# A change to a kernel

A Trainium2 kernel in raw Bass. Each change is traced through the code before it is run; then its result is given, and at the end why.

## The inputs

From the reference program:

~~~python
D_MODEL = 1024
BATCH = 1
SEQ = 1024
DEPTH = 2
N_HEADS = 8
HEAD_DIM = 64
ATT_WIDTH = N_HEADS * HEAD_DIM
POOL_GROUPS = 4
POOL_WIDTH = D_MODEL - ATT_WIDTH
POOL_GROUP_DIM = POOL_WIDTH // POOL_GROUPS
POOL_WINDOWS = (2, 4, 8, 16)
MIX_WIDTH = ATT_WIDTH + POOL_WIDTH
IN_WIDTH = 3 * ATT_WIDTH + POOL_WIDTH
DILATED_BRANCHES = ((128, 1), (512, 4), (2048, 16))
ROT_DIM = HEAD_DIM // 4
ROPE_THETA = 500000.0
N_EXPERT_GROUPS = 4
EXPERTS_PER_GROUP = 4
N_EXPERTS = N_EXPERT_GROUPS * EXPERTS_PER_GROUP
TOP_K_IN_GROUP = 2
D_EXPERT = D_MODEL // 4
RMS_EPS = 1e-6
NEG_INF = -1e30
kernel_name = "hybrid_dilated_attn_pool_hiermoe"
_drawn_inputs = setup_inputs
def setup_inputs(seed: int = 0) -> dict:
    key = jax.random.key(seed)
    ks = jax.random.split(key, 16)
    f32 = jnp.float32
    nrm = lambda k, shape: jax.random.normal(k, shape, dtype=f32)
    return {
        "x": nrm(ks[0], (BATCH, SEQ, D_MODEL)),
        "norm1_gain": 1.0 + 0.02 * nrm(ks[1], (DEPTH, D_MODEL)),
        "w_in": nrm(ks[2], (DEPTH, D_MODEL, IN_WIDTH)) * D_MODEL ** -0.5,
        "q_norm_gain": 1.0 + 0.02 * nrm(ks[3], (DEPTH, HEAD_DIM)),
        "k_norm_gain": 1.0 + 0.02 * nrm(ks[4], (DEPTH, HEAD_DIM)),
        "w_pool": nrm(ks[5], (DEPTH, POOL_GROUPS, POOL_GROUP_DIM, POOL_GROUP_DIM)) * POOL_GROUP_DIM ** -0.5,
        "pool_scale": 1.0 + 0.02 * nrm(ks[6], (DEPTH, POOL_WIDTH)),
        "w_out": nrm(ks[7], (DEPTH, MIX_WIDTH, D_MODEL)) * MIX_WIDTH ** -0.5,
        "norm2_gain": 1.0 + 0.02 * nrm(ks[8], (DEPTH, D_MODEL)),
        "w_group": nrm(ks[9], (DEPTH, D_MODEL, N_EXPERT_GROUPS)) * D_MODEL ** -0.5,
        "b_group": 0.01 * nrm(ks[10], (DEPTH, N_EXPERT_GROUPS)),
        "w_router": nrm(ks[11], (DEPTH, D_MODEL, N_EXPERTS)) * D_MODEL ** -0.5,
        "b_router": 0.01 * nrm(ks[12], (DEPTH, N_EXPERTS)),
        "w_gate": nrm(ks[13], (DEPTH, N_EXPERTS, D_MODEL, D_EXPERT)) * D_MODEL ** -0.5,
        "w_up": nrm(ks[14], (DEPTH, N_EXPERTS, D_MODEL, D_EXPERT)) * D_MODEL ** -0.5,
        "w_down": nrm(ks[15], (DEPTH, N_EXPERTS, D_EXPERT, D_MODEL)) * D_EXPERT ** -0.5,
    }
def setup_inputs(seed=0):
    import zlib
    import numpy as np
    out = dict(_drawn_inputs(seed))
    spreads = {}
    factors = {'q_norm_gain': 6.743, 'k_norm_gain': 8.0, 'b_group': 2.873, 'b_router': 4.261}
    for name, (base, spread) in spreads.items():
        noise = np.random.default_rng([zlib.crc32(name.encode()), seed]).standard_normal(out[name].shape)
        drawn = base * np.exp(spread * noise) if base else spread * noise
        out[name] = __import__('jax').numpy.asarray(drawn.astype(out[name].dtype))
    for name, factor in factors.items():
        out[name] = (out[name] * factor).astype(out[name].dtype)
    return out
~~~

## The kernel

This version passes the check below. Parts that the changes do not touch are left out, as marked.

~~~python
import math
from contextlib import ExitStack
import numpy as np
import concourse.bass as bass
from concourse import mybir
P = 128
DEPTH, SEQ, D = 2, 1024, 1024
HEADS, HD = 8, 64
ATT = HEADS * HD
NG, GD = 4, 128
POOL_WINDOWS = (2, 4, 8, 16)
BRANCHES = ((128, 1), (512, 4), (2048, 16))
# ... lines 13 to 17 left out
T = SEQ // P
K = D // P
PAIRS = HEADS // 2
BLOCKS = (2 * SEQ - NE) // P + NE
# ... lines 22 to 43 left out
BIAS = BLOCKS
# ... lines 45 to 70 left out
def trunk(nc, x, norm1_gain, w_in, q_norm_gain, k_norm_gain, w_pool, pool_scale, w_out,
# ... lines 72 to 75 left out
    ds = bass.ds
    ctx = ExitStack()
    with ctx:
        def sb(name, shape, dt=f32):
            return ctx.enter_context(nc.sbuf_tensor(name, shape, dt))
        def sem(name):
            return ctx.enter_context(nc.semaphore(name))
# ... lines 83 to 85 left out
        xr = sb("x_res", [P, T, D])
# ... lines 87 to 102 left out
        A = sb("arena", [P, 8192])
# ... lines 104 to 109 left out
        st = sb("st", [P, 160])
# ... lines 111 to 114 left out
        ps = ctx.enter_context(nc.psum_tensor("ps", [P, 8, 512], f32))
# ... lines 116 to 144 left out
        xs = A[:, 0:D]
        sqz = A[:, 1024:1536].rearrange("p (h c) -> p h c", c=HD)
# ... lines 147 to 150 left out
        u_nat = A[:, 7168:7680].rearrange("p (g c) -> p g c", g=NG)
# ... lines 152 to 171 left out
        gain2_row = A[:, 0:D]
        experts = big[:, :]
        def raw_gu(e, h):
            return experts[:, ds(((e + 2) % SLOTS) * E_ALL + AT_E + h * HALF_GU, HALF_GU)]
        sg, act = A[:, 7904:8160], A[:, 4352:4608]
        aT = A[:, 4608:4864].rearrange("p (k n) -> p k n", n=P)
        y = [xr[:, 2 + RING + i, :] for i in range(RING)]
        ident = cst[:, C_ID:C_ID + P]
        low = cst[:, C_LOW:C_LOW + P]
        ones = cst[:, C_ONE:C_ONE + P]
        desc = cst[:, C_DESC:C_DESC + 4]
# ... lines 183 to 189 stand in the diff
        win_split = sem("win_split")
        gain_in = sem("gain_in")
        z_done = sem("z_done")
        sqz_done = sem("sqz_done")
        var_ready = sem("var_ready")
        sdz = sem("sdz")
        zqk_free = sem("zqk_free")
        v_copied = sem("v_copied")
        u_copied = sem("u_copied")
        qk_ready = sem("qk_ready")
        tqk_done = sem("tqk_done")
        t_evac = sem("t_evac")
# ... lines 202 to 204 left out
        staged = sem("staged")
        s_done = sem("s_done")
        sm_ready = sem("sm_ready")
# ... lines 208 to 211 left out
        pt1_ev = sem("pt1_ev")
        pv_done = sem("pv_done")
        o_ev = sem("o_ev")
# ... lines 215 to 230 left out
        ge_exp = sem("ge_exp")
        dm_ready = sem("dm_ready")
        dm_exp = sem("dm_exp")
# ... lines 234 to 236 left out
        listed = sem("listed")
        rows_known = sem("rows_known")
# ... lines 239 to 245 stand in the diff
        xgT_ready = sem("xgT_ready")
        xg_top = sem("xg_top")
        gu_top = sem("gu_top")
# ... lines 249 to 251 left out
        silu_done = sem("silu_done")
        a_ready = sem("a_ready")
        a_t_done = sem("a_t_done")
        aT_ready = sem("aT_ready")
        dn_done = sem("dn_done")
        y0_ready = sem("y0_ready")
        y1_ready = sem("y1_ready")
        rows_t = sem("rows_t")
        rows_in = sem("rows_in")
        s_passed = sem("s_passed")
        def upto(l, per_layer, n):
            return l * per_layer + n + BIAS
# ... lines 264 to 282 left out
        class Chain:
            def __init__(self, eng, s):
                self.eng, self.s, self.n = eng, s, 0
            def link(self, ins):
                ins.then_inc(self.s, 1)
                self.n += 1
                self.eng.wait_ge(self.s, self.n)
            def restart(self):
                self.eng.sem_clear(self.s)
                self.n = 0
        def steps(eng, n, body, chain=None, ring=2, sure=0, maybe=None, begun=False):
            if not begun:
                body(0, 0, 0)
            loops = (n - 2) // ring
            for lo, hi in ((0, sure), (sure, loops)):
                if lo == hi:
                    continue
                if maybe and lo == sure:
                    body = maybe
                with eng.Fori(lo, hi) as j:
                    if chain:
                        chain.restart()
                    for i in range(1, ring + 1):
                        body(ring * j + i, i % ring, j + i // ring)
            if chain:
                chain.restart()
# ... lines 309 to 314 stand in the diff
            return (slot + 1) % RING, m + 1 if slot == RING - 1 else m
        def first(t):
            return isinstance(t, int) and t == 0
        def near_end(t, n):
            return isinstance(t, int) and t >= n - 2
        def last(t, n):
            return isinstance(t, int) and t == n - 1
# ... lines 322 to 333 left out
        for name, n in (("tmp", 512), ("tmp2", 512), ("OH1", T * NE), ("OH2", T * NE), ("off", T * NE),
# ... lines 335 to 341 left out
        ROW_PARAMS = ((norm1_gain, G1, K), (norm2_gain, G2, K), (pool_scale, PSC, NG))
        block = ctx.enter_context(nc.Block())
        @block.sync
# ... lines 345 to 351 stand in the diff
                sp.dma_start(par_rows[DEPTH * at:DEPTH * (at + n), :], src.rearrange("l (k p) -> (l k) p", p=P))\
                    .then_inc(s_rows, 16)
            def load_in(l, i, c):
                win = w_in[ds(l, 1), :, :].rearrange("a (k p) n -> p (a k) n", p=P)
# ... lines 356 to 360 left out
            for l in range(DEPTH):
                for src, at, n in ((q_norm_gain, GQK, HD), (k_norm_gain, GQK + HD, HD), (b_group, BIAS_R, EG),
                                   (b_router, BIAS_R + EG, NE)):
                    sp.dma_start(par_all[:, l, at:at + n], src[l, :].partition_broadcast(P)).then_inc(s_par, 16)
            sp.wait_ge(s_ms, 2)
            with sp.Fori(0, DEPTH) as l:
                wout = w_out[ds(l, 1), :, :].rearrange("a (k p) n -> p (a k) n", p=P)
                with sp.If(l > 0):
                    used = sp.value_load(start_i[0:1, NE:NE + 1], min_val=2 * SEQ // P, max_val=BLOCKS)
                    sp.wait_ge(s_add, upto_added(0, used))
# ... lines 371 to 377 stand in the diff
                    for t in range(2):
                        sp.wait_ge(s_again[t], l * 16)
                        sp.sem_inc(x_ready, 1)
                    for i in range(RING):
                        sp.wait_ge(s_xg[i], l * (16 * USES[i]))
                        sp.sem_inc(s_passed, 1)
                    for t in range(2, 2 + RING):
                        sp.dma_start(xr[:, t, :], out[t * P:(t + 1) * P, :]).then_inc(s_again[t], 16)
                    for t in range(2, 2 + RING):
                        sp.wait_ge(s_again[t], l * 16)
                        sp.sem_inc(x_ready, 1)
                    sp.wait_ge(s_add, upto_added(l, 0))
                    sp.sem_inc(s_passed, 1)
                    for t in range(2 + RING, T):
                        sp.dma_start(xr[:, t, :], out[t * P:(t + 1) * P, :]).then_inc(s_again[t], 16)
                    for t in range(2 + RING, T):
                        sp.wait_ge(s_again[t], l * 16)
                        sp.sem_inc(x_ready, 1)
                sp.wait_ge(pm_done, upto(l, 2 * NG, 0))
# ... lines 397 to 399 left out
                sp.wait_ge(x_ready, upto(l, T, T))
                load_in(l, 2, 1)
                sp.wait_ge(win_split, upto(l, 8, 2))
# ... lines 403 to 425 left out
                sp.wait_ge(pm_done, upto(l, 2 * NG, 2 * NG))
                sp.dma_start(gain2_row, norm2_gain[ds(l, 1), :].to_broadcast([P, D])).then_inc(s_gain2, 16)
# ... lines 428 to 441 left out
                sp.sem_inc(s_passed, 1)
                for e in range(SLOTS, NE + 2):
                    if e < NE:
                        ended = sp.value_load(start_i[0:1, e - SLOTS + 1:e - SLOTS + 2], min_val=0, max_val=BLOCKS)
                        sp.wait_ge(gu_split, upto(l, 2 * BLOCKS, 2 * ended))
                        sp.sem_inc(s_passed, 1)
# ... lines 448 to 451 left out
                    if d >= SLOTS:
                        ended = sp.value_load(start_i[0:1, d - SLOTS + 1:d - SLOTS + 2], min_val=0, max_val=BLOCKS)
                        sp.wait_ge(dn_done, upto(l, BLOCKS, ended))
                        sp.sem_inc(s_passed, 1)
# ... lines 456 to 459 left out
                with sp.If(l < DEPTH - 1):
# ... lines 461 to 467 stand in the diff
            nc.gpsimd.memset(st[:, 159:160], EPS).then_inc(s_ms, 1)
            nc.gpsimd.memset(start_i[:, :], BLOCKS).then_inc(s_ms, 1)
            pool.wait_ge(s_ms, 2)
            for s in (x_ready, pooled, wo_split):
                pool.sem_inc(s, BIAS)
            pool.wait_ge(s_x[0], 16)
            pool.sem_inc(x_ready, 1)
            pool.wait_ge(s_win[0][1], 16)
            pool.dma_start(xr[:, 1, :], x[0, P:2 * P, :]).then_inc(s_x[1], 16)
            pool.wait_ge(s_win[1][1], 16)
            for t in range(2, T):
                pool.dma_start(xr[:, t, :], x[0, t * P:(t + 1) * P, :]).then_inc(s_x[t], 16)
            for t in range(1, T):
                pool.wait_ge(s_x[t], 16)
                pool.sem_inc(x_ready, 1)
# ... lines 483 to 489 left out
            with pool.Fori(0, DEPTH) as l:
                ch.restart()
                pool.wait_ge(t_evac, upto(l, 3 * T, 3 * T))
# ... lines 493 to 495 left out
                pool.sem_inc(s_passed, 1)
# ... lines 497 to 499 left out
                def pool_group(g):
                    win = POOL_WINDOWS[g]
                    u = uT[:, g, :]
                    src, step, bufs = u, 1, [sA, sB]
                    while step < win:
# ... lines 505 to 508 left out
                        src, step = dst, 2 * step
# ... lines 510 to 517 left out
                    pool.wait_ge(pooled, upto(l, NG, g + 1))
                    pool.sem_inc(s_passed, 1)
# ... lines 520 to 526 left out
                for h in range(2):
                    pool.wait_ge(s_wout[h], (l + 1) * 16)
                    pool.sem_inc(s_passed, 1)
# ... lines 530 to 532 left out
                pool.sem_inc(s_passed, 1)
                split_out(1, K * 512 - H1, K * 512).then_inc(wo_split, 1)
                pool.wait_ge(rows_known, upto(l, 1, 1))
                for i in range(2):
                    pool.wait_ge(s_tok[i], (l + 1) * (16 * (T // 2)) + 1)
                    pool.sem_inc(s_passed, 1)
                def load_rows(j, slot, m):
                    if not first(j):
                        pool.wait_ge(xtm_done, upto(l, BLOCKS, j - RING + 1))
                        pool.wait_ge(s_xg[slot], l * (16 * USES[slot]) + 16 * m)
                        pool.sem_inc(s_passed, 1)
                    pool.indirect_dma_start(
                        out=xg[slot], out_offset=None, in_=token_rows,
# ... lines 546 to 551 stand in the diff
                    pool.sem_inc(s_passed, 1)
                    pool.indirect_dma_start(
# ... lines 554 to 556 left out
                pool.sem_inc(s_passed, 1)
                for j in range(BLOCKS):
                    load_rows(j, j % RING, j // RING)
                    if j >= AHEAD:
# ... lines 561 to 566 stand in the diff
            sc = nc.scalar
            for s in (params, q_high_in, k_high_in, win_top, gain_in, sd1, sqz_done, sdz, cat_top, v_copied, u_copied, t_evac, p_ready, pt0_ev, at_ev, sd2,
                      ge_exp, dm_exp, silu_done, aT_ready, y1_ready, xg_top, gu_top):
                a_.sem_inc(s, BIAS)
            for s in s_tok:
                a_.sem_inc(s, 1)
            for g in range(2):
                k = slice(g * K // 2, (g + 1) * K // 2)
                a_.dma_start(raw_in[0][:, k, :], w_in[0, :, 0:512].rearrange("(k p) n -> p k n", p=P)[:, k, :])\
                    .then_inc(s_win[0][g], 16)
            ch = Chain(a_, s_act)
# ... lines 578 to 586 stand in the diff
            def in_high(l, i, halves=range(2)):
                raw = raw_in[i].rearrange("p k n -> p (k n)")
                for g in halves:
                    c = slice(g * HALF_IN, (g + 1) * HALF_IN)
                    a_.wait_ge(s_win[i][g], l * 16 + 16)
                    sc.activation(w_in_hi[i % 2][:, c], raw[:, c], ACT.Copy).then_inc(win_top, 1)
            def first_gain(l):
                sc.activation(par[:, G1:G1 + K], par_flat[:, ds(l * NPAR + G1, K)], ACT.Copy).then_inc(gain_in, 1)
            square_x(0, 0, 0)
            a_.wait_ge(rows_t, 1)
            for src, at, n in ROW_PARAMS:
                sc.activation(par_all[:, :, at:at + n], ps[:, 7, DEPTH * at:DEPTH * (at + n)]
                              .rearrange("p (l n) -> p l n", l=DEPTH), ACT.Copy).then_inc(rows_in, 1)
# ... lines 600 to 604 left out
            with a_.Fori(0, DEPTH) as l:
                ch.restart()
                a_.wait_ge(x_ready, upto(l, T, 1))
                sc.activation(par[:, K:NPAR], par_flat[:, ds(l * NPAR + K, NPAR - K)], ACT.Copy).then_inc(params, 1)
                def evac_turned(h, t, n):
# ... lines 610 to 612 left out
                    sc.activation(dst, ps[:, bank, :].rearrange("p (a c) -> p a c", c=P), ACT.Copy).then_inc(t_evac, 1)
                def heads(a):
                    return slice(HD * a, HD * (a + 1)), slice(HD * (1 - a), HD * (2 - a))
                def q_top(p, a):
                    own, other = heads(a)
                    sc.activation(q_parts[a][own, :], qT[own, p, :], ACT.Copy).then_inc(q_high_in, 1)
                def k_top(p, a, c=slice(0, SEQ)):
                    own, other = heads(a)
                    sc.activation(k_high[a][own, c], kT[own, p, c], ACT.Copy).then_inc(k_high_in, 1)
                def in_act(t, par_, h):
                    n = h * T + t
# ... lines 624 to 633 stand in the diff
                    a_.wait_ge(var_ready, upto(l, 2 * T, n + 1))
                    sc.activation(st[:, 32:40], st[:, 16:24], ACT.Sqrt).then_inc(sdz, 1)
                    if not first(t):
                        evac_turned(h, t - 1, h)
                        if h:
                            evac_turned(h, t - 1, 2)
                    if h and last(t, T):
                        a_.wait_ge(t_evac, upto(l, 3 * T, 3 * T - 2))
                        k_top(0, 0, slice(0, SEQ - P))
# ... lines 643 to 655 stand in the diff
                a_.wait_ge(t_evac, upto(l, 3 * T, 3 * T - 1))
                k_top(0, 0, slice(SEQ - P, SEQ))
                evac_turned(1, T - 1, 2)
                def exp(m):
                    i, b = m % T, m % 2
                    nk = (i + 1) * P
                    a_.wait_ge(sm_ready, upto(l, ROWS_A, m + 1))
                    sc.activation(pr[m % 3][:, 0:nk], pr[m % 3][:, 0:nk], ACT.Exp, scale=-1.0,
                                  bias=st[:, 64 + m % 16:65 + m % 16],
                                  accum_out=st[:, 80 + m % 16:81 + m % 16]).then_inc(p_ready, 1)
                def att_evac(p):
                    for h in range(2):
                        a_.wait_ge(at_done, upto(l, 2 * PAIRS, p * 2 + h + 1))
                        sc.activation(attT[:, p, h * 512:(h + 1) * 512], ps[:, 4 + h, :], ACT.Copy).then_inc(at_ev, 1)
                exp(0)
                for m in range(ROWS_A):
# ... lines 672 to 678 left out
                    sc.activation(prT[b][:, 0:nb, :], ps[:, 4, 0:nb * P]
                                  .rearrange("p (a c) -> p a c", c=P), ACT.Copy).then_inc(pt0_ev, 1)
# ... lines 681 to 695 left out
                def store_tokens(t, par_):
                    a_.wait_ge(xs2_ready, upto(l, T, t + 1))
                    a_.dma_start(token_rows[ds(t * P, P), :], xs2[par_]).then_inc(s_tok[par_], 16)
                    a_.dma_start(out[ds(t * P, P), :], xr[:, t, :]).then_inc(s_base, 16)
                def cat_high(t, par_):
# ... lines 701 to 703 left out
                    sc.activation(cat_hi[par_][:, 4:8, :], poolT[:, :, ds(t * P, P)], ACT.Copy).then_inc(cat_top, 1)
                a_.wait_ge(at_ev, upto(l, 2 * PAIRS, 2 * PAIRS))
                a_.wait_ge(pv_done, upto(l, 16 * PAIRS, 16 * PAIRS))
                a_.wait_ge(poolT_ready, upto(l, 2 * NG, 2 * NG))
                cat_high(0, 0)
                def out_act(t, par_, m):
# ... lines 710 to 715 left out
                    sc.activation(st[:, 2 + par_:3 + par_], st[:, par_:par_ + 1], ACT.Sqrt,
                                      bias=eps, scale=1.0 / D).then_inc(sd2, 1)
# ... lines 718 to 720 left out
                sc.activation(R("ee"), R("ge"), ACT.Exp).then_inc(ge_exp, 1)
                a_.wait_ge(dm_ready, upto(l, 1, 1))
                sc.activation(R("e2"), R("dm"), ACT.Exp).then_inc(dm_exp, 1)
                def gu_high(raw, t, slot, h):
                    sc.activation(gu_hi[(2 * slot + h) % 3], raw, ACT.Copy).then_inc(gu_top, 1)
                def expert_of(t):
                    return a_.value_load(block_e[0:1, ds(t, 1)], min_val=0, max_val=NE - 1)
                def rows_high(t):
                    a_.wait_ge(xtm_done, upto(l, BLOCKS, t + 1))
                    sc.activation(xgT_hi, ps[:, 0:2, :].rearrange("p a (k n) -> p (a k) n", n=P), ACT.Copy)\
                        .then_inc(xg_top, 1)
                def moe_down(t, slot, m):
                    a_.wait_ge(dn_done, upto(l, BLOCKS, t + 1))
                    if not first(t):
                        a_.wait_ge(s_add, upto_added(l, t))
                        a_.sem_inc(s_passed, 1)
                    sc.activation(y[slot][:, 512:1024], ps[:, 5, :], ACT.Copy).then_inc(y1_ready, 1)
                def moe_act(t, slot, m):
                    if not last(t, BLOCKS):
                        raw = raw_gu(expert_of(t + 1), 1)
                    if not near_end(t, BLOCKS):
                        e2 = expert_of(t + 2)
                        raw2 = raw_gu(e2, 0)
                    if not last(t, BLOCKS):
# ... lines 745 to 747 left out
                    sc.activation(sg, ps[:, 2, 0:FE], ACT.Silu).then_inc(silu_done, 1)
                    if not last(t, BLOCKS):
                        a_.wait_ge(xgT_ready, upto(l, BLOCKS, t + 1))
# ... lines 751 to 754 left out
                    sc.activation(aT, ps[:, 3, 0:FE].rearrange("p (k c) -> p k c", c=P), ACT.Copy).then_inc(aT_ready, 1)
# ... lines 756 to 758 left out
                def maybe_down(t, slot, m):
                    with a_.If(used > t):
                        a_.wait_ge(silu_done, upto(l, BLOCKS, t + 1))
                        a_.wait_ge(aT_ready, upto(l, BLOCKS, t + 1))
                        if not last(t, BLOCKS):
                            a_.wait_ge(gu_split, upto(l, 2 * BLOCKS, 2 * t + (4 if near_end(t, BLOCKS) else 5)))
                            a_.wait_ge(xg_top, upto(l, BLOCKS, t + 2))
                        moe_down(t, slot, m)
# ... lines 767 to 773 stand in the diff
                        moe_act(t, slot, m)
                    with a_.Else():
                        maybe_down(t - 1, *before(slot, m))
                        a_.sem_inc(silu_done, 1)
                        a_.sem_inc(aT_ready, 1)
                        if not last(t, BLOCKS):
                            a_.sem_inc(gu_top, 1 if near_end(t, BLOCKS) else 2)
                            a_.sem_inc(xg_top, 1)
# ... lines 782 to 785 left out
                a_.sem_inc(s_passed, 1)
                used = a_.value_load(start_i[0:1, NE:NE + 1], min_val=2 * SEQ // P, max_val=BLOCKS)
                e1 = expert_of(1)
                for i in range(2):
                    a_.wait_ge(s_tok[i], (l + 1) * (16 * (T // 2)) + 1)
                    a_.sem_inc(s_passed, 1)
                a_.wait_ge(s_base, (l + 1) * (16 * T))
                a_.sem_inc(s_passed, 1)
# ... lines 794 to 797 left out
                steps(a_, BLOCKS, moe_act, ring=RING, sure=SURE, maybe=maybe_act)
                maybe_down(BLOCKS - 1, (BLOCKS - 1) % RING, (BLOCKS - 1) // RING)
# ... lines 800 to 815 stand in the diff
            ch.link(ve.memset(wr_all[:, DEPTH * K * NR:], 0.0))
            def rsqrt(ss, sd, r, tmp, scale):
                ch.link(ve.tensor_scalar(tmp, ss, scale, EPS, ALU.mult, ALU.add))
                ch.link(ve.reciprocal(r, sd))
                ch.link(ve.tensor_tensor(out=tmp, in0=tmp, in1=r, op=ALU.mult))
                ch.link(ve.tensor_tensor(out=tmp, in0=tmp, in1=r, op=ALU.mult))
                ch.link(ve.tensor_scalar(tmp, tmp, -0.5, 1.5, ALU.mult, ALU.add))
                ch.link(ve.tensor_tensor(out=r, in0=tmp, in1=r, op=ALU.mult))
            def times_gain(dst, gain, banks, waited):
                for h in range(2):
                    ins = ve.tensor_tensor(out=dst[:, 4 * h:4 * h + 4, :],
                                           in0=ps[:, banks + h, :].rearrange("p (a c) -> p a c", c=P),
                                           in1=spread(gain[:, 4 * h:4 * h + 4], P), op=ALU.mult)
# ... lines 829 to 843 stand in the diff
                for h in range(2):
                    ins = ve.tensor_tensor(out=hi[:, 4 * h:4 * h + 4, :],
                                           in0=ps[:, h, :].rearrange("p (a c) -> p a c", c=P),
                                           in1=spread(par[:, G1 + 4 * h:G1 + 4 * h + 4], P), op=ALU.mult)
                ch.link(ins)
                for k in range(K):
                    ins = ve.scalar_tensor_tensor(out=lo[:, k, :], in0=ps[:, k // 4, (k % 4) * P:(k % 4 + 1) * P],
                                                  scalar=par[:, G1 + k:G1 + k + 1], in1=hi[:, k, :].bitcast(f32),
                                                  op0=ALU.mult, op1=ALU.subtract)
                ins.then_inc(hT_ready, 1)
            def in_low(l, i, halves=range(2)):
                raw = raw_in[i].rearrange("p k n -> p (k n)")
                for g in halves:
                    c = slice(g * HALF_IN, (g + 1) * HALF_IN)
                    dve.wait_ge(win_top, upto(l, 8, 2 * i + g + 1))
                    ve.tensor_tensor(out=w_in_lo[i % 2][:, c], in0=raw[:, c],
                                     in1=w_in_hi[i % 2][:, c].bitcast(f32), op=ALU.subtract).then_inc(win_split, 1)
            def first_q_low(l):
                dve.wait_ge(q_high_in, upto(l, 2 * PAIRS, 1))
                ve.tensor_tensor(out=q_parts[0][HD:P, :], in0=qT[0:HD, 0, :],
                                 in1=q_parts[0][0:HD, :].bitcast(f32), op=ALU.subtract)
                dve.wait_ge(z_done, upto(l, 4 * T, 4 * T - 2))
                ve.memset(k_low[0][HD:P, :].bitcast(f32), 0.0)
            def in_dve(l, t, par_, h):
# ... lines 868 to 887 stand in the diff
                dve.wait_ge(sqz_done, upto(l, 2 * T, n + 1))
                ch.link(ve.tensor_reduce(st[:, 16:24], sqz, AX.X, ALU.add))
                ch.link(ve.tensor_scalar(st[:, 16:24], st[:, 16:24], 1.0 / HD, EPS, ALU.mult, ALU.add))
                dve.sem_inc(var_ready, 1)
                dve.wait_ge(sdz, upto(l, 2 * T, n + 1))
                r, tmp, var = st[:, 48:56], st[:, 96:104], st[:, 16:24]
                scale = HD ** -0.5 if h == 0 else 1.0
                ch.link(ve.reciprocal(r, st[:, 32:40]))
# ... lines 896 to 902 stand in the diff
                elif h == 1:
                    dve.wait_ge(tqk_done, upto(l, 3 * T, T - 1))
                ve.tensor_tensor(out=z, in0=ps[:, 2 + 2 * par_, :].rearrange("p (h c) -> p h c", c=HD),
                                 in1=spread(r, HD), op=ALU.mult).then_inc(zqk_free, 1)
                dve.wait_ge(zqk_free, upto(l, 2 * T, n + 1))
                g = par[:, GQK + HD * h:GQK + HD * (h + 1)].unsqueeze(1).to_broadcast([P, HEADS, HD])
                ch.link(ve.tensor_tensor(out=z, in0=z, in1=g, op=ALU.mult))
                half = ROT // 2
                def table(at, lo, n):
                    return cst[:, ds(at + lo + t * ROT, n)].unsqueeze(1).to_broadcast([P, HEADS, n])
                ve.tensor_tensor(out=rope[:, 0, :, :], in0=z[:, :, 0:ROT], in1=table(C_COS, 0, ROT), op=ALU.mult)
                ve.tensor_tensor(out=rope[:, 1, :, 0:half], in0=z[:, :, half:ROT], in1=table(C_SIN, 0, half), op=ALU.mult)
# ... lines 915 to 925 stand in the diff
            dve.wait_ge(params, upto(0, 1, 1))
            dve.wait_ge(s_cst, 16)
# ... lines 928 to 935 stand in the diff
                    ve.tensor_tensor(out=k_low[a][own, c], in0=kT[own, p, c],
                                     in1=k_high[a][own, c].bitcast(f32), op=ALU.subtract)
                def k_copy(p, a, c=slice(0, SEQ)):
                    own, other = slice(HD * a, HD * (a + 1)), slice(HD * (1 - a), HD * (2 - a))
                    return ve.tensor_copy(k_high[a][other, c], kT[own, p, c])
                def q_low(p, a, n):
                    own, other = slice(HD * a, HD * (a + 1)), slice(HD * (1 - a), HD * (2 - a))
# ... lines 943 to 948 left out
                ins.then_inc(staged, 1)
# ... lines 950 to 952 left out
                def mask(m):
# ... lines 954 to 962 left out
                    dve.sem_inc(s_passed, 1)
                    ve.tensor_tensor_reduce(
                        out=pr[m % 3][:, 0:nk], in0=ps[:, 2 * b:2 * b + 2, :].rearrange("p a c -> p (a c)")[:, 0:nk],
                        in1=cst[:, C_MASK + SEQ - nk:C_MASK + SEQ], scale=-1.0, scalar=3.0e38, op0=ALU.add,
                        op1=ALU.min, accum_out=st[:, 64 + n:65 + n]).then_inc(sm_ready, 1)
                def half_evac(m):
# ... lines 969 to 972 left out
                    ve.tensor_copy(prT[b][:, 4:i + 1, :], ps[:, 5, 0:(i - 3) * P]
                                   .rearrange("p (a c) -> p a c", c=P)).then_inc(pt1_ev, 1)
                def over_sum(hd):
# ... lines 976 to 980 left out
                    ve.tensor_tensor(out=att[:, p, :, HD * a:HD * (a + 1)],
                                     in0=ps[:, 6 + a, :].rearrange("p (t c) -> p t c", c=HD),
                                     in1=spread(r, HD), op=ALU.mult).then_inc(o_ev, 1)
# ... lines 984 to 1159 left out
                dve.sem_inc(s_passed, 1)
# ... lines 1161 to 1172 left out
                def y_evac(t, slot, m):
                    dve.wait_ge(dn_done, upto(l, BLOCKS, t + 1))
                    dve.wait_ge(y1_ready, upto(l, BLOCKS, t + 2 - RING))
# ... lines 1176 to 1183 left out
                def moe_dve(t, slot, m):
# ... lines 1185 to 1190 left out
                    dve.wait_ge(silu_done, upto(l, BLOCKS, t + 1))
# ... lines 1192 to 1199 left out
                def maybe_evac(t, slot, m):
                    with dve.If(used > t):
                        y_evac(t, slot, m)
                        dve.wait_ge(a_ready, upto(l, BLOCKS, t + 1))
                        if not last(t, BLOCKS):
                            dve.wait_ge(xgT_ready, upto(l, BLOCKS, t + 2))
                        dve.wait_ge(y0_ready, upto(l, BLOCKS, t + 1))
                        dve.sem_inc(s_passed, 1)
                    with dve.Else():
                        dve.sem_inc(y0_ready, 1)
                def maybe_dve(t, slot, m):
                    with dve.If(used > t):
                        moe_dve(t, slot, m)
                    with dve.Else():
                        maybe_evac(t - 1, *before(slot, m))
                        if not last(t, BLOCKS):
                            dve.sem_inc(xgT_ready, 1)
                            dve.sem_inc(gu_split, 1 if near_end(t, BLOCKS) else 2)
                        dve.sem_inc(a_ready, 1)
                steps(dve, BLOCKS, moe_dve, ring=RING, sure=SURE, maybe=maybe_dve)
# ... lines 1220 to 1230 stand in the diff
                    dve.wait_ge(params, upto(l + 1, 1, 1))
                    norm_qk(l + 1, 0, 0, 0)
                ch.restart()
        @block.tensor
        def _(pe):
            te = nc.tensor
            for s in (xt_done, z_done, tqk_done, s_done, pt0_done, pt1_done, pv_done, at_done, pm_done,
                      op_done, xt2_done, rt_done, ranks, listed, gates_listed, xtm_done, gu_done, gu_half, a_t_done, dn_done):
                pe.sem_inc(s, BIAS)
# ... lines 1240 to 1242 left out
            def transposes(bank, srcs):
                for i, src in enumerate(srcs):
                    ins = te.transpose(ps[:, bank + i // 4, (i % 4) * P:(i % 4 + 1) * P], src, ident)
                return ins
            def cols(ap, n):
# ... lines 1248 to 1255 stand in the diff
                    for k in range(K):
                        if split is not None and k % (K // 2) == 0:
                            pe.wait_ge(win_split, upto(l, 8, 2 * split + k // (K // 2) + 1))
# ... lines 1259 to 1262 left out
                def turn(h, t, par_):
                    zr = zn[par_].rearrange("p h c -> p (h c)")
                    pe.wait_ge(qk_ready, upto(l, 2 * T, h * T + t + 1))
                    pe.wait_ge(t_evac, upto(l, 3 * T, t if h == 0 else T + 2 * t))
                    transposes(6, cols(zr, 4)).then_inc(tqk_done, 1)
# ... lines 1268 to 1273 stand in the diff
                    pe.wait_ge(hT_ready, upto(l, 2 * T, n + 1))
                    if not (h == 0 and first(t)):
                        pe.wait_ge(zqk_free, upto(l, 2 * T, n - 1))
                    z(par_, 0, 2 * h if first(t) else None)
                    if not first(t):
                        turn(h, t - 1, 1 - par_)
                        if h:
                            turn_u(t - 1)
                    elif h:
                        turn(0, T - 1, 1 - par_)
                    if h == 0 or not last(t, T):
                        xt(n + 1)
                    if h == 0 and not first(t):
                        pe.wait_ge(v_copied, upto(l, T, t - 1))
                    elif h:
                        pe.wait_ge(v_copied, upto(l, T, T))
                        if not first(t):
# ... lines 1291 to 1297 stand in the diff
                pe.wait_ge(v_copied, upto(l, T, T))
                pe.wait_ge(zqk_free, upto(l, 2 * T, 2 * T))
                pe.sem_inc(s_passed, 1)
                def scores(m):
                    a, i, b = m // T % 2, m % T, m % 2
                    if i == 0:
                        pe.wait_ge(staged, upto(l, 2 * PAIRS, m // T + 1))
                    if m >= 2:
                        pe.wait_ge(sm_ready, upto(l, ROWS_A, m - 1))
# ... lines 1307 to 1314 left out
                def probs_t(m):
# ... lines 1316 to 1320 left out
                    if i >= 4:
                        pe.wait_ge(pt1_ev, upto(l, 8 * PAIRS, m // T * 4 + i - 4))
                        transposes(5, blocks[4:]).then_inc(pt1_done, 1)
                def probs_v(m):
                    hd, i, b = m // T, m % T, m % 2
                    pe.wait_ge(pt0_ev, upto(l, ROWS_A, m + 1))
                    if i >= 4:
                        pe.wait_ge(pt1_ev, upto(l, 8 * PAIRS, hd * 4 + i - 3))
                    if i == 0 and hd >= 2:
                        pe.wait_ge(o_ev, upto(l, HEADS, hd - 1))
# ... lines 1331 to 1334 left out
                def att_t(p):
                    pe.wait_ge(o_ev, upto(l, HEADS, 2 * p + 2))
                    pe.wait_ge(pt0_ev, upto(l, ROWS_A, min(16 * p + 20, ROWS_A)))
                    pe.wait_ge(pt1_ev, upto(l, 8 * PAIRS, 8 * p + 8))
# ... lines 1339 to 1355 left out
                pe.wait_ge(pooled, upto(l, NG, NG))
                for n in range(2 * NG):
                    g, h = n // 2, n % 2
                    if n >= 4:
                        pe.wait_ge(poolT_ready, upto(l, 2 * NG, n - 3))
# ... lines 1361 to 1416 left out
                def xtm(t, slot, m):
# ... lines 1418 to 1420 left out
                    else:
                        pe.wait_ge(xgT_ready, upto(l, BLOCKS, t))
                    transposes(0, cols(xg[slot], K)).then_inc(xtm_done, 1)
# ... lines 1424 to 1440 left out
                def down(t):
                    pe.wait_ge(aT_ready, upto(l, BLOCKS, t + 1))
# ... lines 1443 to 1449 stand in the diff
                            ins = te.matmul(ps[:, 4 + h, :], aT[:, k, :], big[:, ds(at + (E_GU + k * D + 512 * h), 512)],
# ... lines 1451 to 1453 left out
                used = pe.value_load(start_i[0:1, NE:NE + 1], min_val=2 * SEQ // P, max_val=BLOCKS)
# ... lines 1455 to 1461 left out
                def moe_pe(t, slot, m):
                    pe.wait_ge(xgT_ready, upto(l, BLOCKS, t + 1))
                    if not first(t):
                        pe.wait_ge(a_ready, upto(l, BLOCKS, t))
                    pe.sem_inc(s_passed, 1)
# ... lines 1467 to 1474 left out
                    transposes(3, cols(act, 2)).then_inc(a_t_done, 1)
                def maybe_down(t):
                    with pe.If(used > t):
                        down(t)
                        if not last(t, BLOCKS):
                            pe.wait_ge(xtm_done, upto(l, BLOCKS, t + 2))
                        pe.wait_ge(dn_done, upto(l, BLOCKS, t + 1))
                        pe.sem_inc(s_passed, 1)
                    with pe.Else():
                        pe.sem_inc(dn_done, 1)
                def maybe_pe(t, slot, m):
# ... lines 1486 to 1496 stand in the diff
_INS = ["x", "norm1_gain", "w_in", "q_norm_gain", "k_norm_gain", "w_pool", "pool_scale", "w_out", "norm2_gain",
# ... lines 1498 to 1510 left out
~~~

## The check

Each version is built for the chip and then run in the instruction-level simulator with its race detector on. The run must end, and the outputs must be finite and agree with the reference within bounds. A version can fail by a data race, a semaphore race, a deadlock, NaN or inf, wrong values, a read of memory that it has not written, or a refusal by the build. The simulator fills memory that was never written with NaN and refuses most reads of bytes that still belong to an earlier tile.

## Change 1, to the kernel above

~~~diff
--- before.py
+++ after.py
@@ -183,7 +183,7 @@
         x_ready = sem("x_ready")
         params = sem("params")
         sd1 = sem("sd1")
-        xs_ready = sem("xs_ready")
+        r_ready = sem("r_ready")
         xt_done = sem("xt_done")
         hT_ready = sem("hT_ready")
         win_top = sem("win_top")
@@ -239,7 +239,8 @@
         routed = sem("routed")
         gate_parts = sem("gate_parts")
         gates_listed = sem("gates_listed")
-        spare_may = sem("spare_may")
+        may_add = sem("may_add")
+        may_clear = sem("may_clear")
         gu_loaded = sem("gu_loaded")
         dn_loaded = sem("dn_loaded")
         xtm_done = sem("xtm_done")
@@ -309,6 +310,7 @@
             for t in range(1 + ring * loops, n):
                 body(t, t % ring, t // ring)
         SURE = (2 * SEQ // P - 1) // RING
+        SPARE = BLOCKS - 2 * SEQ // P
         def before(slot, m):
             return (slot - 1) % RING, m - 1 if slot == 0 else m
         def after(slot, m):
@@ -345,7 +347,7 @@
         def _(sp):
             sp.sem_inc(gu_loaded, BIAS)
             sp.sem_inc(dn_loaded, BIAS)
-            sp.sem_inc(spare_may, BIAS)
+            sp.sem_inc(may_clear, BIAS)
             sp.dma_start(xr[:, 0, :], x[0, 0:P, :]).then_inc(s_x[0], 16)
             sp.dma_start(ident, consts[:, C_ID:C_ID + P]).then_inc(s_id, 16)
             for src, at, n in ROW_PARAMS:
@@ -371,7 +373,8 @@
                     sp.sem_inc(s_passed, 1)
                     for t in range(2):
                         sp.dma_start(xr[:, t, :], out[t * P:(t + 1) * P, :]).then_inc(s_again[t], 16)
-                    sp.sem_inc(spare_may, 1)
+                    sp.sem_inc(may_add, SPARE)
+                    sp.sem_inc(may_clear, 1)
                     sp.wait_ge(dn_done, upto(l, BLOCKS, used - BLOCKS))
                     sp.wait_ge(gu_split, upto(l, 2 * BLOCKS, 0))
                     load_in(l, 1, 2)
@@ -461,7 +464,8 @@
                     ended = sp.value_load(start_i[0:1, NE - 3:NE - 2], min_val=0, max_val=BLOCKS)
                     sp.wait_ge(dn_done, upto(l, BLOCKS, ended))
                     load_in((l + 1) % DEPTH, 0, 0)
-            sp.sem_inc(spare_may, 1)
+            sp.sem_inc(may_add, SPARE)
+            sp.sem_inc(may_clear, 1)
         @block.gpsimd
         def _(pool):
             ch = Chain(pool, s_pool)
@@ -546,6 +550,7 @@
                         in_offset=bass.IndirectOffsetOnAxis(ap=row_tok[:, j:j + 1], axis=0),
                         bounds_check=SEQ - 1, oob_is_err=False).then_inc(s_xg[slot], 16)
                 def add_rows(j):
+                    pool.wait_ge(may_add, j + 1)
                     pool.wait_ge(y0_ready, upto(l, BLOCKS, j + 1))
                     pool.sem_inc(s_passed, 1)
                     pool.wait_ge(y1_ready, upto(l, BLOCKS, j + 1))
@@ -561,6 +566,8 @@
                         add_rows(j - AHEAD)
                 for j in range(BLOCKS - AHEAD, BLOCKS):
                     add_rows(j)
+                pool.wait_ge(may_clear, upto(l, 1, 1))
+                pool.sem_clear(may_add)
             pool.wait_ge(s_add, upto_added(DEPTH, 0))
         @block.scalar
         def _(a_):
@@ -578,9 +585,8 @@
             eps = st[:, 159:160]
             def square_x(l, t, par_):
                 a_.wait_ge(x_ready, upto(l, T, t + 1))
-                if not first(t):
-                    a_.wait_ge(xs_ready, upto(l, 2 * T, t))
-                    a_.wait_ge(xt_done, upto(l, 2 * T, t))
+                if t >= 2:
+                    a_.wait_ge(r_ready, upto(l, T, t - 1))
                 ch.link(sc.activation(xs, xr[:, t, :], ACT.Square, accum_out=st[:, par_:par_ + 1]))
                 sc.activation(st[:, 2 + par_:3 + par_], st[:, par_:par_ + 1], ACT.Sqrt,
                               bias=eps, scale=1.0 / D).then_inc(sd1, 1)
@@ -624,10 +630,12 @@
                     if h == 0 and not last(t, T):
                         square_x(l, t + 1, 1 - par_)
                     if h and last(t, T):
-                        a_.wait_ge(xt_done, upto(l, 2 * T, 2 * T))
+                        a_.wait_ge(t_evac, upto(l, 3 * T, T))
                         q_top(0, 0)
                     a_.wait_ge(z_done, upto(l, 4 * T, 2 * n + 1))
-                    sc.activation(sqz, ps[:, 2 + 2 * par_, :].rearrange("p (h c) -> p h c", c=HD), ACT.Square)\
+                    a_.wait_ge(r_ready, upto(l, T, t + 1))
+                    sc.activation(sqz, ps[:, 2 + 2 * par_, :].rearrange("p (h c) -> p h c", c=HD), ACT.Square,
+                                  scale=st[:, 128 + t:129 + t])\
                         .then_inc(sqz_done, 1)
                     if h == 0 and last(t, T):
                         in_high(l, 2)
@@ -643,13 +651,15 @@
                     a_.wait_ge(z_done, upto(l, 4 * T, 2 * n + 2))
                     src = ps[:, 3 + 2 * par_, :]
                     if h == 0:
-                        sc.activation(v[:, t, :], src, ACT.Copy).then_inc(v_copied, 1)
+                        sc.activation(v[:, t, :], src, ACT.Copy, scale=st[:, 128 + t:129 + t]).then_inc(v_copied, 1)
                     else:
-                        sc.activation(u_nat, src.rearrange("p (g c) -> p g c", g=NG), ACT.Copy).then_inc(u_copied, 1)
+                        sc.activation(u_nat, src.rearrange("p (g c) -> p g c", g=NG), ACT.Copy,
+                                      scale=st[:, 128 + t:129 + t]).then_inc(u_copied, 1)
                     if h == 0 and last(t, T):
                         in_high(l, 3)
                 for h in range(2):
-                    steps(a_, T, lambda t, par_, m: in_act(t, par_, h), ch)
+                    for t in range(T):
+                        in_act(t, t % 2, h)
                     if h == 0:
                         evac_turned(0, T - 1, 0)
                 evac_turned(1, T - 1, 1)
@@ -767,7 +777,6 @@
                         a_.wait_ge(y1_ready, upto(l, BLOCKS, t + 1))
                         a_.sem_inc(s_passed, 1)
                     with a_.Else():
-                        a_.wait_ge(spare_may, upto(l, 1, 1))
                         a_.sem_inc(y1_ready, 1)
                 def maybe_act(t, slot, m):
                     with a_.If(used > t):
@@ -800,16 +809,15 @@
                 with a_.If(l < DEPTH - 1):
                     ch.restart()
                     sc.activation(st[:, 158:159], eps, ACT.Sqrt)
-                    in_high(l + 1, 0, [0])
+                    first_gain(l + 1)
+                    in_high(l + 1, 0)
                     square_x(l + 1, 0, 0)
-                    first_gain(l + 1)
-                    in_high(l + 1, 0, [1])
                     in_high(l + 1, 1)
         @block.vector
         def _(dve):
             ve = nc.vector
             ch = Chain(dve, s_dve)
-            for s in (staged, win_split, xs_ready, hT_ready, var_ready, zqk_free, qk_ready, sm_ready, pt1_ev, o_ev,
+            for s in (staged, win_split, r_ready, hT_ready, var_ready, zqk_free, qk_ready, sm_ready, pt1_ev, o_ev,
                       poolT_ready, cat_ready, x_upd, xs2_ready, h2T_ready, logits, ge_ready, dm_ready, onehots, located, rows_known, routed,
                       xgT_ready, a_ready, y0_ready, gate_parts, gu_split):
                 dve.sem_inc(s, BIAS)
@@ -829,15 +837,8 @@
                 ins.then_inc(waited, 1)
             def norm_x(l, t, par_):
                 dve.wait_ge(sd1, upto(l, T, t + 1))
-                r = st[:, 4 + par_:5 + par_]
-                rsqrt(st[:, par_:par_ + 1], st[:, 2 + par_:3 + par_], r, st[:, 6:7], 1.0 / D)
-                ve.tensor_copy(st[:, ds(128 + t, 1)], r)
-                ve.tensor_scalar(xs, xr[:, t, :], r, None, ALU.mult).then_inc(xs_ready, 1)
-            def norm_x_again(l, t):
-                dve.wait_ge(xt_done, upto(l, 2 * T, T + t))
-                dve.sem_inc(s_passed, 1)
-                ch.link(ve.tensor_copy(st[:, 7:8], st[:, ds(128 + t, 1)]))
-                ve.tensor_scalar(xs, xr[:, t, :], st[:, 7:8], None, ALU.mult).then_inc(xs_ready, 1)
+                rsqrt(st[:, par_:par_ + 1], st[:, 2 + par_:3 + par_], st[:, 128 + t:129 + t], st[:, 6:7], 1.0 / D)
+                dve.sem_inc(r_ready, 1)
             def gain1(l, n, par_):
                 dve.wait_ge(xt_done, upto(l, 2 * T, n + 1))
                 hi, lo = hT_hi[par_], hT_lo[par_]
@@ -868,20 +869,14 @@
                 n = h * T + t
                 if h and last(t, T):
                     first_q_low(l)
-                if h == 0:
-                    if not last(t, T):
-                        norm_x(l, t + 1, 1 - par_)
-                    else:
-                        norm_x_again(l, 0)
-                elif not (first(t) or last(t, T)):
-                    norm_x_again(l, t + 1)
+                if h == 0 and not last(t, T):
+                    norm_x(l, t + 1, 1 - par_)
                 if h == 0 or not last(t, T):
                     gain1(l, n + 1, 1 - par_)
                 if h == 0 and last(t, T):
                     in_low(l, 2)
                 norm_qk(l, t, par_, h)
                 if h == 0 and last(t, T):
-                    norm_x_again(l, 1)
                     in_low(l, 3)
             def norm_qk(l, t, par_, h):
                 n = h * T + t
@@ -896,7 +891,8 @@
                 ch.link(ve.tensor_tensor(out=tmp, in0=var, in1=r, op=ALU.mult))
                 ch.link(ve.tensor_tensor(out=tmp, in0=tmp, in1=r, op=ALU.mult))
                 ch.link(ve.tensor_scalar(tmp, tmp, -0.5 * scale, 1.5 * scale, ALU.mult, ALU.add))
-                ch.link(ve.tensor_tensor(out=r, in0=tmp, in1=r, op=ALU.mult))
+                ch.link(ve.scalar_tensor_tensor(out=r, in0=tmp, scalar=st[:, 128 + t:129 + t], in1=r,
+                                                op0=ALU.mult, op1=ALU.mult))
                 z = zn[par_]
                 if not first(t):
                     dve.wait_ge(tqk_done, upto(l, 3 * T, t - 1 if h == 0 else T + 2 * t - 3))
@@ -915,11 +911,10 @@
                 ch.link(ve.tensor_tensor(out=rope[:, 1, :, half:ROT], in0=z[:, :, 0:half],
                                          in1=table(C_SIN, half, half), op=ALU.mult))
                 ve.tensor_tensor(out=z[:, :, 0:ROT], in0=rope[:, 0, :, :], in1=rope[:, 1, :, :], op=ALU.add).then_inc(qk_ready, 1)
+            dve.wait_ge(gain_in, upto(0, 1, 1))
+            gain1(0, 0, 0)
             norm_x(0, 0, 0)
-            dve.wait_ge(gain_in, upto(0, 1, 1))
-            in_low(0, 0, [0])
-            gain1(0, 0, 0)
-            in_low(0, 0, [1])
+            in_low(0, 0)
             in_low(0, 1)
             norm_x(0, 1, 1)
             gain1(0, 1, 1)
@@ -928,8 +923,8 @@
             norm_qk(0, 0, 0, 0)
             with dve.Fori(0, DEPTH) as l:
                 ch.restart()
-                steps(dve, T, lambda t, par_, m: in_dve(l, t, par_, 0), ch, begun=True)
-                steps(dve, T, lambda t, par_, m: in_dve(l, t, par_, 1), ch)
+                for n in range(1, 2 * T):
+                    in_dve(l, n % T, n % 2, n // T)
                 def k_lower(p, a, n, c=slice(0, SEQ)):
                     own = slice(HD * a, HD * (a + 1))
                     dve.wait_ge(k_high_in, upto(l, 2 * PAIRS + 1, n))
@@ -1220,11 +1215,10 @@
                 maybe_evac(BLOCKS - 1, (BLOCKS - 1) % RING, (BLOCKS - 1) // RING)
                 ch.restart()
                 with dve.If(l < DEPTH - 1):
-                    in_low(l + 1, 0, [0])
-                    norm_x(l + 1, 0, 0)
-                    in_low(l + 1, 0, [1])
+                    in_low(l + 1, 0)
                     dve.wait_ge(gain_in, upto(l + 1, 1, 1))
                     gain1(l + 1, 0, 0)
+                    norm_x(l + 1, 0, 0)
                     in_low(l + 1, 1)
                     norm_x(l + 1, 1, 1)
                     gain1(l + 1, 1, 1)
@@ -1248,8 +1242,9 @@
                 return [ap[:, i * P:(i + 1) * P] for i in range(n)]
             with pe.Fori(0, DEPTH) as l:
                 def xt(n):
-                    pe.wait_ge(xs_ready, upto(l, 2 * T, n + 1))
-                    transposes(0, cols(xs, K)).then_inc(xt_done, 1)
+                    if n < T:
+                        pe.wait_ge(x_ready, upto(l, T, n + 1))
+                    transposes(0, cols(xr[:, n % T, :], K)).then_inc(xt_done, 1)
                 def z(par_, i, split):
                     hi = w_in_hi[i].rearrange("p (k n) -> p k n", k=K)
                     lo = w_in_lo[i].rearrange("p (k n) -> p k n", k=K)
@@ -1268,6 +1263,7 @@
                 def turn_u(t):
                     pe.wait_ge(u_copied, upto(l, T, t + 1))
                     transposes(7, [u_nat[:, g, :] for g in range(NG)]).then_inc(tqk_done, 1)
+                pe.wait_ge(xgT_ready, upto(l, BLOCKS, 0))
                 xt(0)
                 def in_pe(t, par_, h):
                     n = h * T + t
@@ -1291,7 +1287,8 @@
                             pe.wait_ge(u_copied, upto(l, T, t - 1))
                     z(par_, 1, 2 * h + 1 if first(t) else None)
                 for h in range(2):
-                    steps(pe, T, lambda t, par_, m: in_pe(t, par_, h))
+                    for t in range(T):
+                        in_pe(t, t % 2, h)
                 turn(1, T - 1, (T - 1) % 2)
                 turn_u(T - 1)
                 pe.wait_ge(t_evac, upto(l, 3 * T, 3 * T))
@@ -1443,7 +1440,7 @@
                     if not first(t):
                         pe.wait_ge(y0_ready, upto(l, BLOCKS, t))
                         pe.wait_ge(y1_ready, upto(l, BLOCKS, t))
-                    pe.sem_inc(s_passed, 1)
+                    pe.sem_inc(may_add, 1)
                     at = weights(t)
                     for h in range(2):
                         for k in range(2):
@@ -1486,11 +1483,12 @@
                     with pe.If(used > t):
                         moe_pe(t, slot, m)
                     with pe.Else():
+                        if not last(t, BLOCKS):
+                            pe.wait_ge(xtm_done, upto(l, BLOCKS, t + 1))
+                            pe.sem_inc(xtm_done, 1)
                         maybe_down(t - 1)
                         pe.sem_inc(gu_half, 1)
                         pe.sem_inc(gu_done, 1)
-                        if not last(t, BLOCKS):
-                            pe.sem_inc(xtm_done, 1)
                         pe.sem_inc(a_t_done, 1)
                 steps(pe, BLOCKS, moe_pe, ring=RING, sure=SURE, maybe=maybe_pe)
                 maybe_down(BLOCKS - 1)
~~~

### Trace

1. Hunks in diff order.
- Names: `xs_ready` becomes `r_ready`. `spare_may` becomes `may_add` plus `may_clear`. `SPARE = BLOCKS - 16` is new.
- SP: `BIAS` goes to `may_clear`. In the `l > 0` branch and after the loop, `may_add` gets `SPARE` and `may_clear` gets 1.
- Pool: `add_rows(j)` waits for `may_add >= j + 1`. The layer end waits for `may_clear`, then clears `may_add`.
- ACT: `square_x` waits change. `sqz`, `v` and `u_nat` take `scale=st[:, 128+t]`. `q_top` waits on `t_evac`. Loops are unrolled, the spare wait is gone, and the tail is reordered.
- DVE: `norm_x` writes only `st[:, 128+t]`, and `norm_x_again` is gone. `norm_qk` folds in r, loops are unrolled, and head and tail are reordered.
- PE: `xt` transposes `xr` directly and waits on `x_ready`. An `xgT_ready` wait precedes `xt(0)`. `down` increments `may_add`. The spare `xtm_done` increment moves earlier, behind a wait.

2. Arithmetic. Is r applied exactly once everywhere? The projection of raw x times gain is z/r. `sqz` is Square(r * z_raw), so var is the old var. `r = tmp * st[128+t] * r` gives the q/k factor times r. `v` and `u_nat` are scaled by r. Gain is per contraction row and r per token, so they commute. Both q and k go through `norm_qk`, while v and u go through the ACT copies, so all four quarters are covered.

3. Operands. ACTIVATE takes a `[128,1]` scale, and the Trainium skill's page "ScalarE: Activation LUTs" gives `func(scale * in + bias)` with pointer operands. PSUM in and SBUF out is legal. `scalar_tensor_tensor` has all its operands in SBUF at partition 0.

4. `st[:, 128+t]`: written before read? `norm_x(t)` links all six ops of `rsqrt`, then does `dve.sem_inc(r_ready, 1)`, so the value has landed. ACT waits for `upto(l, T, t + 1)` before `sqz`, and `v` follows it. For t=0 `norm_x(0,0,0)` precedes `norm_qk`, and for t=1 `norm_x(.,1,1)` does too. `in_dve(1)` produces t=2, and `in_dve(6)` t=7. The total is 8 per layer, matching T.

5. `square_x` reuse of `st[:, par_]`. At t=2 the slot was last read by `norm_x(0)`, and the wait is `r_ready >= BIAS+1`, which is exactly that. At t=7 it is 6, which is `norm_x(5)`. `xs` is now junk output of ACT alone, and its writes are linked.

6. Banks 0 and 1. `xt(n+1)` overwrites what `gain1(n)` reads. `in_pe` waits for `hT_ready >= n+1` before `xt(n+1)`, which closes it for n=0, 7 and 14. For `xt(0)` of layer 1 the readers are the MoE's. `xgT_ready >= BIAS + 31` stands in front. The xgT lines themselves are omitted, but they follow ACT's high part.

7. `xr` as transpose source. At n=0 in layer 0, `x_ready = BIAS+1` comes from the pool after `s_x[0]`. At n=7 it is 8. For n>=8 all tiles are already waited for. In layer 1 SP increments after `s_again[t]`. The identity wait for PE would stand in omitted lines 1240-1242.

8. `q_top(0, 0)` at h=1, t=7. The lost `xt_done` wait covered PE's reads of `xs`, which no longer exist. Its source `qT` needs 8 evacuations of h=0, and `t_evac >= BIAS+8` is that. The declaration of `q_parts` is omitted. DVE's `z_done >= 4T-2 = 30` guards `k_low`.

9. Deadlock at the start? DVE waits for `gain_in`, then `xt_done` 1. PE needs x, the identity, the parameter rows and the opening count of `xgT_ready`. `norm_x(0,1,1)` needs `sd1` 2. ACT issues `square_x(1)` at the head of `in_act(0)`, with no `r_ready` wait for t=1. `gain1(0,1,1)` needs `xt(1)`, issued after `z(0)` with `win_split` 1 and 2, already produced by `in_low(0,0)`. The cycle does not form.

10. Chains. Unrolled DVE has about sixteen links a tile and no clears in between. `self.n` tracks them, and the layer top restarts. No conditional link crosses a restart.

11. Spare branch in PE. At t=used, `xtm_done >= t+1` was met by the transposes of block t, issued in the previous trip. The increment then makes t+2. `maybe_down(t-1)` waits for t+1, which is met.

12. `may_add`, layer 0. BLOCKS = 2032//128 + 16 = 31, so SPARE = 15. `down(t)` increments once for each used block, and `used` lies between 16 and 31. For j < used, who can meet `may_add >= j+1`? SP's +15 comes after `sp.wait_ge(s_add, upto_added(0, used))`, thus after the pool passed `add_rows(used-1)`. Only PE's increments can meet those waits. For j >= used, used+15 >= 31 suffices. Each wait has one possible source.

13. The clear. `may_clear` follows SP's +15 in program order. PE's increments are covered by the `y0_ready` waits of each used j. In layer 1, PE reaches `down(0)` only after the pool's gathers, which come after the clear.

14. `may_add`, layer 1. SP's second increment is `sp.sem_inc(may_add, SPARE)` after the loop. What precedes it? With `l = 1`, `sp.If(l < DEPTH - 1)` is skipped. The last printed waits are those of the expert loads: `dn_done >= ended` for expert `d - SLOTS`, which lags the final experts. No `s_add` wait stands there, unlike in step 12.

15. Take used = 20 and suppose SP finishes its loads when PE has done 14 downs. `may_add` jumps from 14 to 29. The pool's wait for j=16 (`>= 17`) is met by SP's 15, although PE's increment for `down(16)` has not occurred. In another order PE makes 17 first and meets the same wait. Two engines' unordered increments can satisfy one wait.

16. Does something later close it? `y0_ready >= j+1` and `y1_ready >= j+1` still hold the add's data back, so values stay right. They come after the `may_add` wait and do not order SP's increment against it. The old `spare_may` had a single incrementer, SP, so its missing wait at the end was harmless. The shared counter makes it matter.

17. Weighing. The projection rewrite closes everywhere printed. Nothing found gives wrong data or a cycle. The fault is in the last layer: `may_add` is raised by PE and SP without order while the pool waits on intermediate values. The overlap is normal, because SP ends once the last expert weights have landed. A detector of semaphore races is expected to report it. The remaining doubt is whether the detector accepts commuting increments, or whether an unseen line near SP's loads orders them.

Verdict before the run: it fails with a semaphore race (chance of passing: 36 in 100).

### Result

The version failed with a semaphore race.

~~~text
SemaphoreRace: Pool (I-1417) waits for semaphore $159 may_add >= 18, which can be met by PE (I-10907) (incremented it to 18) and also by SP (I-908) (incremented it to 33): on hardware the wait may pass after either.
~~~

## Trying a fix

Steps 14 and 15 found it: `may_add >= 18` is Pool's `add_rows(17)`; PE's increment reaches 18, and SP's 15 makes 33. The increment after SP's loop needs the `s_add` wait that layer 0's has, reaching `used` adds.

~~~diff
--- before.py
+++ after.py
@@ -465,4 +465,7 @@
                     sp.wait_ge(dn_done, upto(l, BLOCKS, ended))
                     load_in((l + 1) % DEPTH, 0, 0)
+            used = sp.value_load(start_i[0:1, NE:NE + 1], min_val=2 * SEQ // P, max_val=BLOCKS)
+            sp.wait_ge(s_add, upto_added(DEPTH - 1, used))
+            sp.sem_inc(s_passed, 1)
             sp.sem_inc(may_add, SPARE)
             sp.sem_inc(may_clear, 1)
~~~

SP's 15 now follows every used add, hence every Pool wait for `j < used`; those waits belong to PE alone. Spare waits need at most 31, and `used + 15` is at least 31. No cycle appears: used adds never need SP's final increments. The risks are the left-out `upto_added`, one more register load after the loop, and an unrelated fault that the early stop hid, chiefly in the rewritten projection. Chance of passing: 77 in 100.

The patched version passed the check.

The pass bears out that the missing order before SP's last increment was the fault, and that no other fault shows in the check; the patched version was not run on a chip. The patch cures the fault and keeps `may_add` shared. It gives up SP's early release in the last layer: spare adds now wait until the used ones have landed. By the rule, a wait by SP on `dn_done` for the used blocks would order its increment too, after all of PE's; that was not run. `upto_added` is left out, so what its count covers is inferred from its use in layer 0.

## Why change 1 failed

A wait for a count tolerates an increment that it does not count, and whose size lets it meet the wait in a counted one's place, only if that increment is ordered after the wait, or after the increments that it does count. The message itself says that the wait may pass after either engine. In layer 0, `sp.wait_ge(s_add, upto_added(0, used))` supplies the order. Before the change, `spare_may` had SP as its one incrementer, so nothing could race with the last increment.

On a chip (not run) the early pass looks harmless by the code. `y0_ready` and `y1_ready` still gate every add, and the clear follows all 31 of those waits as well as `may_clear`. In the first kernel `spare_may` had only SP as incrementer.

The trace in hindsight. Steps 14 and 15 decided it, and step 12 had already named the wait that the end of the kernel lacked. The doubt in step 17 is settled: that increments commute does not excuse them, and no left-out line ordered SP's. Two incrementers are no fault in themselves, for the patched version keeps both PE and SP on `may_add` and passes.

Step 6 leaned on left-out xgT lines, step 7 on left-out identity waits, and step 14 on the printed part of the expert loads. The patched version leaves the projection rewrite untouched, so its pass speaks for steps 2 to 11 as a whole in the simulator, though not for any hunk alone. Two details of the trace are wrong without weight. In step 1, `norm_x` also writes the scratch `st[:, 6:7]`. In step 10, sixteen links hold only for the six unrolled tiles that run `norm_x`; the other nine have nine or ten.

To carry over. When a change makes two engines increment one counter that a third waits on at intermediate values, check for each wait that every increment it does not count is ordered after it or after the ones it counts, in the last iteration and after the loop too. Later waits that protect the data do not remove the semaphore race.
